# A change to a kernel

A Trainium2 kernel in Tile. Each change is traced through the code before it is run; then its result is given, and at the end why.

## The inputs

From the reference program:

~~~python
D_MODEL = 1024
BATCH = 1
SEQ = 2048
DEPTH = 1
DEC_BATCH = 1
DEC_SEQ = 32
PAST_LEN = 2048
CHUNK = 64
D_MIX = D_MODEL
N_HEADS_ATTN = 8
HEAD_DIM = 64
D_ATTN = N_HEADS_ATTN * HEAD_DIM
D_CONV = D_MIX - D_ATTN
CONV_WIDTH = 3
D_FF = 2816
FFN_CONV_WIDTH = 3
Q_BLOCK = 128
ALPHA = (2 * DEPTH) ** 0.25
BETA = (8 * DEPTH) ** -0.25
LN_EPS = 1e-5
D_IN = 3 * D_ATTN + N_HEADS_ATTN + 3 * D_CONV
SPLITS = [D_ATTN, 2 * D_ATTN, 3 * D_ATTN, 3 * D_ATTN + N_HEADS_ATTN,
          3 * D_ATTN + N_HEADS_ATTN + D_CONV, 3 * D_ATTN + N_HEADS_ATTN + 2 * D_CONV]
kernel_name = "fox_shortconv_convffn_deepnorm_stream_step"
_first_inputs = setup_inputs
_narrow_inputs = setup_inputs
~~~

The reference program's inputs, by name, type and shape:

~~~text
x_prompt: float32 [1, 2048, 1024]
x_sample: float32 [1, 32, 1024]
cache_k: float32 [1, 1, 2048, 8, 64]
cache_v: float32 [1, 1, 2048, 8, 64]
cache_logf: float32 [1, 1, 2048, 8]
state_mix_conv: float32 [1, 1, 2, 512]
state_ffn_conv: float32 [1, 1, 2, 2816]
w_in: float32 [1, 1024, 3080]
b_f: float32 [1, 8]
conv_w: float32 [1, 3, 512]
conv_b: float32 [1, 512]
w_out: float32 [1, 1024, 1024]
ln1_g: float32 [1, 1024]
ln1_b: float32 [1, 1024]
w_up: float32 [1, 1024, 5632]
ffn_conv_w: float32 [1, 3, 2816]
ffn_conv_b: float32 [1, 2816]
w_down: float32 [1, 2816, 1024]
ln2_g: float32 [1, 1024]
ln2_b: float32 [1, 1024]
~~~

## The kernel

This version passes the check below. Parts that the changes do not touch are left out, as marked.

~~~python
from contextlib import ExitStack
import concourse.bass as bass
import concourse.tile as tile
from concourse import mybir
from concourse._compat import with_exitstack
F32 = mybir.dt.float32
F32R = mybir.dt.float32r
BF16 = mybir.dt.bfloat16
AF = mybir.ActivationFunctionType
ALU = mybir.AluOpType
AX = mybir.AxisListType
PSUM = bass.MemoryType.PSUM
DRAM = bass.MemoryType.DRAM
T = 2048
TS = 32
DM = 1024
KD = 8
H = 8
NG = 4
# ... lines 20 to 25 stand in the diff
    return GT + TS if j == 0 else GT
def wide(g):
    return 528 if g == 0 else 512
class Stores:
    def __init__(self, dma):
        self.dma = dma
        self.waiting = []
    def __call__(self, out, in_):
        self.waiting.append((out, in_))
# ... lines 35 to 38 left out
    def take(self, other):
        self.waiting += other.waiting
        other.waiting = []
class Kernel:
# ... lines 43 to 48 left out
    def dma(self, out, in_, eng=None):
        plain = lambda a: a.bitcast(F32) if a.dtype == F32R else a
        (eng or self.nc.sync).dma_start(plain(out), plain(in_))
    def hi(self, out, in_, eng):
# ... lines 53 to 55 left out
        elif eng == "act":
            nc.scalar.copy(out, in_)
        else:
            nc.vector.tensor_copy(out, in_)
    def lo(self, out, in_, hi):
        self.nc.vector.tensor_tensor(out=out, in0=in_, in1=hi.bitcast(F32), op=ALU.subtract)
    def three(self, out, sh, sl, mh, ml, start, stop, **kw):
        mm = self.nc.tensor.matmul
        mm(out, sh, mh, start=start, stop=False, **kw)
        mm(out, sh, ml, start=False, stop=False, **kw)
        mm(out, sl, mh, start=False, stop=stop, **kw)
# ... lines 67 to 90 left out
    def scratch(self, dp):
        t = lambda n, s, d=F32: dp.tile(s, d, name=n)
        self.KS = [t(f"ks{c}", [H, 132, GT]) for c in range(NG)]
        self.VS = [[t(f"vs{c}_{q}", [4, 128, 4, 128]) for q in range(2)] for c in range(NG)]
        self.QH = [t(f"qh{c}", [512, width(c)]) for c in range(NG)]
        self.QL = [t(f"ql{c}", [512, width(c)]) for c in range(NG)]
        self.KSs = [t(f"kss{c}", [H, 132, GT if c < 4 else TS]) for c in range(5)]
        self.VSn = [t(f"vsn{q}", [TS, 4, 128]) for q in range(2)]
        self.MX = [t(f"mx{j}", [4, 128, KD, 128], F32) for j in range(NG)]
        self.MXs = t("mxs", [128, KD, TS], F32)
        self.AX = [t(f"ax{n}", [128, DM], F32) for n in range(16)]
# ... lines 102 to 108 stand in the diff
        for k in range(KD):
            if wide and k >= 2:
                if k % 3 == 2:
                    big = wide.tile([128, 2176], F32, tag="p", bufs=5, name="xw")
                r = big[:, n * ((k + 1) % 3):n * ((k + 1) % 3) + n]
# ... lines 114 to 119 left out
            self.lo(b, r, a)
            self.x.append((a, b))
    def pieces(self, wp):
# ... lines 123 to 125 left out
        self.order = (m(2, 0) + [v0] + m(3, 1) + [v1] + m(4, 5, 8)) * NG + m(6, 7, 9) * NG
        self.wp = wp
        for t, n, b in (("wr", 1056, 2), ("wh", 1152, 3), ("wl", 1152, 3), ("pad", 112, 1)):
            wp.tile([128, n], F32 if t in ("wr", "pad") else F32R, tag=t, bufs=b, name="at" + t)
# ... lines 130 to 132 left out
    def fetch(self, upto):
        wp = self.wp
        for s in range(len(self.halves), min(upto, 2 * len(self.order))):
            src, w = self.order[s // 2]
            cuts = [slice(0, 4)] if s else [slice(0, 1), slice(1, 2), slice(2, 4)]
            r = wp.tile([128, 4, 264], F32, tag="wr", bufs=2, name="wr")[:, :, :w]
            a, b = (wp.tile([128, 1152], F32R, tag=t, bufs=3, name=t)[:, :4 * w].rearrange("p (k c) -> p k c", k=4)
                    for t in ("wh", "wl"))
# ... lines 141 to 150 left out
    def ahead(self):
# ... lines 152 to 154 left out
    def fetch_out(self, upto, tiles=None):
# ... lines 156 to 160 left out
                a, b = (self.wp.tile([128, 1152], F32R, tag=t, bufs=3, name=t)[:, :DM] for t in ("wh", "wl"))
# ... lines 162 to 165 left out
    def product(self, j, w, half, acc):
        sl = slice(128 * half, 128 * half + 128)
        out = []
        for c0, c1 in ([(0, GT)] if j else [(0, 272), (272, 544)]):
            ps = acc()[:, :c1 - c0]
            for k in range(KD):
                (wh, wl), (xh, xl) = w[k], self.x[k]
                self.three(ps, wh[:, sl], wl[:, sl], xh[:, c0:c1], xl[:, c0:c1], k == 0, k == KD - 1)
                if k % 2 and k < KD - 1:
                    yield 1.3 * (c1 - c0) / GT
            out.append((ps, slice(c0, c1)))
        return out
    def outputs(self, banks):
        out = []
        for ps, c in banks:
# ... lines 181 to 186 left out
    def qkv(self, j, pools, acc):
# ... lines 188 to 190 left out
        st = self.stores
# ... lines 192 to 290 left out
        for s in range(6):
            w = self.weights()
            half, what = divmod(s, 3)
            if what < 2:
                for e in range(2):
                    banks = yield from self.product(j, w, e, acc)
# ... lines 297 to 310 left out
    def conv(self, j, half, pools, acc):
# ... lines 312 to 316 left out
        ys = []
        st = self.stores
        for e in range(2):
# ... lines 320 to 327 left out
            banks = yield from self.product(j, w, 0, acc)
# ... lines 329 to 332 left out
            banks = yield from self.product(j, w, 1, acc)
# ... lines 334 to 341 left out
            wd = GT if j else GT + TS + 2
# ... lines 343 to 350 left out
        for e in range(2):
            i, y = 2 * half + e, ys[e]
            st.flush()
            banks = yield from self.product(j, w, e, acc)
# ... lines 355 to 363 left out
        rows, nt = lf.shape[:2]
# ... lines 365 to 368 left out
    def sums(self, ps, s, shift):
        rows, _, nt = s.shape[:3]
        n = ps.shape[1]
        order = [(0, 0)] + [(x, t) for t in range(1, nt) for x in range(2)] + [(1, 0)]
        for m, (x, t) in enumerate(order):
            self.nc.tensor.matmul(ps[:, 128 * t:], s[:, x, t, :], self.tri[:rows, shift:shift + n - 128 * t],
                                  start=(m == 0), stop=(m == len(order) - 1))
    def rows(self, ev, st, c, dst, n):
        a = ev.tile([8, GT + TS], F32R, tag="kh", bufs=2, name="ch")[:, :n]
        b = ev.tile([8, GT + TS], F32R, tag="kl", bufs=2, name="cl")[:, :n]
        self.hi(a, c, "dve")
        self.lo(b, c, a)
        st(dst[:, 128], a)
        st(dst[:, 130], b)
# ... lines 383 to 388 left out
        st = Stores(self.dma)
# ... lines 390 to 407 left out
        st = Stores(self.dma)
# ... lines 409 to 443 left out
        nc.scalar.activation(p, p, AF.Exp, bias=neg, accum_out=tot)
        nc.vector.reciprocal(r, tot)
        nc.gpsimd.tensor_scalar(p, p, r, 1.0, op0=ALU.mult, op1=ALU.mult)
    def attend(self, j, at, mmp, ptp, op):
        nc = self.nc
        st = Stores(self.dma)
        def load(h, j=j):
            q1 = at.tile([128, GT], F32R, tag="q1", bufs=2, name="q1")
            q2 = self.q2[h % 2]
            r = slice(64 * h, 64 * h + 64)
            self.dma(q1, self.QH[j][r, :GT].unsqueeze(1).to_broadcast([64, 2, GT]))
            self.dma(q2[0:64], self.QL[j][r, :GT])
            k1, k2 = [], []
            for c in range(j + 1):
                a = at.tile([128, GT], F32R, tag="k1", bufs=5, name="k1")
                b = at.tile([66, GT], F32R, tag="k2", bufs=5, name="k2")
                self.dma(a, self.KS[c][h, 0:128])
                self.dma(b, self.KS[c][h, 0:132:2])
                k1.append(a)
                k2.append(b)
            return q1, q2, k1, k2
# ... lines 465 to 471 left out
        def scores(h, i, ins):
            q1, q2, k1, k2 = ins
            qs = slice(128 * i, 128 * i + 128)
# ... lines 475 to 478 left out
                s = mmp.tile([128, GT], F32, tag="mm", name=f"s{j}s")[:, :w]
# ... lines 480 to 485 left out
        def values(h, pair, ps, vv):
# ... lines 487 to 489 left out
            def transposed(m):
                last = m == nk // 2 - 1
# ... lines 492 to 507 left out
            for m in range(nk // 2):
                last = m == nk // 2 - 1
# ... lines 510 to 512 left out
                order = [(0, ph), (1, ph), (1, pl), (0, pl)]
                for s, (x, pp) in enumerate(order):
                    kt = 2 * m + x
                    part = last and x == 1
                    oo = o[:, 128:256] if part else o
                    cs = slice(256, 384) if part else slice(256 * x, 256 * x + 256)
# ... lines 519 to 521 left out
            t0 = at.tile([128, 256], F32, tag="ot", bufs=2, name="ot")[:64]
# ... lines 523 to 531 left out
        todo = None
        for h in range(H):
            for pair in range(2):
# ... lines 535 to 545 left out
                todo = values(h, pair, ps, vv)
        yield from todo
        self.stores.take(st)
    def attend_sample(self, qs, ev, at, mmp, ptp):
        nc = self.nc
        self.stores.flush()
        for q in qs:
# ... lines 553 to 556 left out
            for e in range(4):
                bs = slice(32 * e, 32 * e + 32)
# ... lines 559 to 566 left out
                s = mmp.tile([128, GT], F32, tag="mm", name="ss")[:, :w]
# ... lines 568 to 580 left out
            o = mmp.tile([128, 4, 128], F32, tag="mm", name="osm")
            for c in range(5):
# ... lines 583 to 592 left out
                self.lo(pl[:rows, :w], pt[:rows, :w], ph[:rows, :w])
                for b in range(nb):
                    v = ev.tile([128, 4, 128], F32R, tag="vs", bufs=2, name="vvs")[:rows]
                    if c < 4:
# ... lines 597 to 601 left out
                        self.lo(v[:, :, 64:128], f, v[:, :, 0:64])
                    else:
                        self.dma(v, self.VSn[q])
                    bs = slice(128 * b, 128 * b + 128)
                    nc.tensor.matmul(o, ph[:rows, bs], v, start=(c == 0 and b == 0), stop=False)
                    nc.tensor.matmul(o, pl[:rows, bs], v, start=False, stop=(c == 4))
                yield 4
            t0 = at.tile([128, 256], F32, tag="ot", bufs=2, name="ots")[:, :128]
            for e in range(4):
                es = slice(32 * e, 32 * e + 32)
                nc.scalar.copy(t0[es], o[es, e, :])
            t1 = at.tile([128, 256], F32, tag="os", bufs=2, name="oss")[:, :64]
            nc.vector.tensor_tensor(out=t1, in0=t0[:, 0:64], in1=t0[:, 64:128], op=ALU.add)
            pt = ptp.tile([64, 128], F32, tag="pt", name="ptx")
            nc.tensor.transpose(pt, t1, self.ident)
            t2 = at.tile([128, 256], F32, tag="ot", bufs=2, name="ox")[:64, :128]
# ... lines 618 to 632 stand in the diff
        nc.vector.tensor_scalar(v, mv[:, 1:2], EPS, None, op0=ALU.add)
        nc.scalar.sqrt(s, v)
        nc.vector.scalar_tensor_tensor(out=y, in0=y, scalar=mv[:, 0:1], in1=g[:rows], op0=ALU.subtract, op1=ALU.mult)
        nc.vector.reciprocal(r, s)
        nc.vector.tensor_scalar(e, r, r, v, op0=ALU.mult, op1=ALU.mult)
        nc.vector.tensor_scalar(e, e, -0.5, 1.5, op0=ALU.mult, op1=ALU.add)
        nc.vector.tensor_scalar(r, r, e, None, op0=ALU.mult)
        nc.vector.scalar_tensor_tensor(out=out, in0=y, scalar=r, in1=b[:rows], op0=ALU.mult, op1=ALU.add)
    def row(self, n):
        return self.rp.tile([128, 1060], F32, tag="row", bufs=6, name="row")[:, :n]
    def bank(self, pp):
        return pp.tile([128, 2, GT], F32, tag="b", bufs=4, name="b")
    def turn(self, item, ps, st):
        t, x1, rows = item
        pts = []
        for half in range(2):
            pt = ps().rearrange("p (k c) -> p k c", k=4)[:, :, :rows]
            for k in range(4):
                c = GT * half + 128 * k
                self.nc.tensor.transpose(pt[:, k, :], x1[:, c:c + 128], self.ident[:rows, :rows])
            pts.append(pt)
        xt = self.row(DM).rearrange("p (k c) -> p k c", k=KD)[:, :, :rows]
        for half, pt in enumerate(pts):
            self.nc.scalar.copy(xt[:, 4 * half:4 * half + 4], pt)
# ... lines 657 to 659 left out
        elif t < 8:
# ... lines 661 to 668 left out
    def mix(self, ra, sb, pp):
        nc = self.nc
        st = self.mst = Stores(self.dma)
        raw = lambda: ra.tile([128, DM], F32, tag="raw", bufs=3, name="m")
        def load(t, eng=None):
            rows = 128 if t < 16 else TS
            if t < 16:
                m = raw().rearrange("p (k c) -> p k c", k=KD)
                mh, ml = (ra.tile([128, KD, 128], F32R, tag=f"m{x}{t % 2}", bufs=1, name="m" + x) for x in "hl")
            else:
                m = raw().rearrange("p (k c) -> p k c", k=KD)[:, :, :rows]
                r = self.rp.tile([128, 1060], F32R, tag="row", bufs=6, name="ms")[:, :2 * KD * TS]
                r = r.rearrange("p (x k c) -> p x k c", x=2, k=KD)
                mh, ml = r[:, 0], r[:, 1]
            self.dma(m, self.MX[t // 4][t % 4] if t < 16 else self.MXs, eng)
            with self.tc.high_priority(100):
                self.hi(mh, m, "pool")
                self.lo(ml, m, mh)
            return mh, ml, pp.tile([128, DM], F32, tag="mix", bufs=3, name="mix")[:rows]
        def product(ins, half, k):
            mh, ml, ps = ins
            cs = slice(GT * half, GT * half + GT)
            self.three(ps[:, cs], mh[:, k, :], ml[:, k, :], wh[k][:, cs], wl[k][:, cs], k == 0, k == KD - 1)
        def finish(t, ps):
            rows = 128 if t < 16 else TS
            x = self.wp.tile([128, 4, 264], F32, tag="wr", bufs=2, name="x").rearrange("p a b -> p (a b)")[:rows, :DM]
            self.dma(x, self.i["xp"][128 * t:128 * t + 128] if t < 16 else self.i["xs"])
            st.flush()
            y, x1 = self.row(DM)[:rows], self.row(DM)[:rows]
            for _ in self.norm(sb, x1, y, rows, g, be, lambda cs: nc.vector.scalar_tensor_tensor(
                    out=y[:, cs], in0=x[:, cs], scalar=ALPHA, in1=ps[:, cs], op0=ALU.mult, op1=ALU.add)):
                pass
            nc.scalar.mul(y, x1, ALPHA)
            st(self.AX[t] if t < 16 else self.AXs, y)
            return t, x1, rows
        xt = lambda: pp.tile([128, GT], F32, tag="xt", bufs=2, name="pxt")
        first = {16: load(16, nc.scalar)}
        first[0] = load(0, nc.scalar)
        g = ra.tile([128, DM], F32, tag="g1", bufs=1, name="g1")
        be = ra.tile([128, DM], F32, tag="b1", bufs=1, name="b1")
        first[1] = load(1, nc.scalar)
        self.fetch_out(3)
        self.fetch_out(KD, lambda k: [ra.tile([128, DM], F32R, tag=f"wo{x}{k}", bufs=1, name="wo" + x) for x in "hl"])
        ra.tile([128, 64], F32, tag="pad", bufs=1, name="pad")
        wh, wl = zip(*self.out)
# ... lines 714 to 719 left out
        last = None
        for t in [16] + list(range(16)):
# ... lines 722 to 732 left out
            last = finish(t, ins[2])
# ... lines 734 to 737 left out
        self.fw, self.halo, self.state, self.news = t("fw", NF, 4), t("halo", NF, 2), t("state", NF, 2), t("news", NF, 2)
# ... lines 739 to 746 left out
    def split(self, w, src, hi="act"):
        self.hi(w[0], src, hi)
        self.lo(w[1], src, w[0])
    def factors(self, a, b):
        sub = lambda o, x, y: self.nc.vector.tensor_tensor(out=o, in0=x, in1=y, op=ALU.subtract)
        b11, b21, b12, b22 = a[:, 0:4], a[:, 4:8], b[:, 0:4], b[:, 4:8]
        yield "b11", b11
        yield "b21", b21
        yield "b22", b22
        sub(b11, b12, b11)
        yield "t1", b11
        sub(b12, b22, b12)
        yield "t3", b12
        sub(b22, b22, b11)
        yield "t2", b22
        sub(b21, b21, b22)
        yield "t4", b21
    LATE = ("t2", "t3", "t4")
    def pair(self, a, b, cols, st):
        for s, v in self.factors(a, b):
# ... lines 767 to 772 left out
            else:
# ... lines 774 to 776 left out
                self.lo(cols(w[:, 1]), v, cols(w[:, 0]))
    def late(self, s):
        for q in range(2):
            v = self.row(1056).rearrange("p (k c) -> p k c", k=2)
            ks = slice(2 * q, 2 * q + 2)
            self.dma(v, self.TD[s][:, ks])
# ... lines 783 to 795 stand in the diff
                if s in todo:
# ... lines 797 to 803 stand in the diff
        add = lambda o, x, y, op: nc.vector.tensor_tensor(out=o, in0=x, in1=y, op=op)
        part = lambda: self.fp.tile([128, 2, 4, 128], F32R, tag="w", bufs=self.RING, name="wp")
        raw = lambda: self.rp.tile([128, DM], F32, tag="wr", bufs=4, name="wr")
# ... lines 807 to 835 stand in the diff
            return r[:, 0:4], r[:, 4:8], a[:, 0:4], a[:, 4:8]
        def sums(g, f):
            if (g, f) not in S:
                a11, a12, a21, a22 = blocks(g, f)
                s1, s2 = (self.fp.tile([128, 4, 128], F32, tag="s", bufs=2, name="s") for _ in range(2))
                add(s1, a21, a22, ALU.add)
                add(s2, s1, a11, ALU.subtract)
                S[g, f] = s1, s2
            return S[g, f]
        def of(g, f, p):
            a11, a12, a21, a22 = blocks(g, f)
            if p == "p7":
                add(a21, a11, a21, ALU.subtract)
            if p == "p3":
                add(a12, a12, sums(g, f)[1], ALU.subtract)
            return {"p1": lambda: a11, "p2": lambda: a12, "p4": lambda: a22, "p7": lambda: a21, "p3": lambda: a12,
                    "p5": lambda: sums(g, f)[0], "p6": lambda: sums(g, f)[1]}[p]()
        def item(g, f, p):
            v = of(g, f, p)
# ... lines 855 to 862 stand in the diff
        for p, v in (("p1", a11), ("p2", a12)):
            w = as_part(self.rp.tile([128, DM], F32R, tag="wr", bufs=4, name="w" + p))
            self.split([w[:, 0], w[:, 1]], v)
            self.W[0, 0, p] = w
        yield
        w = as_part(self.rp.tile([128, 1060], F32R, tag="row", bufs=6, name="wp5"))
        low = self.row(GT).rearrange("p (a b) -> p a b", a=4)
        add(low, a21, a22, ALU.add)
        self.split([w[:, 0], w[:, 1]], low)
        self.W[0, 0, "p5"] = w
        self.held = 3
        yield
        for g in range(2):
            for f in range(NF + 1):
                todo = ["p1", "p6", "p5", "p2", "p7"] if f else ["p1", "p2", "p5", "p6", "p7"]
                if g == 0 and f == 0:
                    todo = todo[3:]
                elif f < NF:
                    while ("u", g, f) not in R:
                        yield
                    yield 1
                    item(g, f, todo.pop(0))
                if f:
# ... lines 886 to 919 stand in the diff
        while self.cost and most and self.held + self.cost <= self.RING:
            self.held += self.cost
            self.cost = next(self.made, 0)
            most -= 1
    def up(self, g, eb, pp, starts=()):
        nc = self.nc
        n = wide(g)
        cuts = [(0, 264), (264, 528)] if g == 0 else [(0, 512)]
        add = lambda o, x, y, op=ALU.add: nc.vector.tensor_tensor(out=o, in0=x, in1=y, op=op)
        starts = list(starts)
        def bank():
            ps = self.bank(pp)
            return ps[:, :, :264] if g == 0 else ps[:, 0]
        def product(ps, f, p, s, start):
            w, x = self.W.pop((g, f, p)), self.X[s][g]
            for b, (c0, c1) in enumerate(cuts):
                out = ps[:, b] if g == 0 else ps
                for k in range(4):
                    self.three(out, w[:, 0, k], w[:, 1, k], x[:, 0, k, c0:c1], x[:, 1, k, c0:c1],
                               start and k == 0, k == 3, skip_group_check=not start)
            self.held -= 1
        def parts(ps, to, h, off, samples):
            prompt = to[:, off:off + 2 * GT]
            if g:
                return [(ps.rearrange("p (q c) -> p q c", q=4),
                         prompt.rearrange("p (q h c) -> p q h c", q=4, h=2)[:, :, h])]
            return [(ps[:, :, 0:256].rearrange("p b (q c) -> p b q c", q=2),
                     prompt.rearrange("p (b q h c) -> p b q h c", b=2, q=2, h=2)[:, :, :, h]),
                    (ps[:, :, 256:264], to[:, samples + 16 * h:samples + 16 * h + 16].rearrange("p (b c) -> p b c", b=2))]
        w = 2 * GT + (TS + 2 if g == 0 else 0)
        live = {}
        def p1(f):
# ... lines 952 to 960 stand in the diff
        def p2(f):
            e = bank()
            product(e, f, "p2", "b21", True)
            with self.tc.high_priority(60):
                for s, o in parts(e, live[f][1], 0, 2, 2 * GT + 4):
                    add(o, s, o)
        def p6(f):
            a, gt = live[f][:2]
            product(a, f, "p6", "t2", False)
            with self.tc.high_priority(60):
                for s, o in parts(a, gt, 1, 2, 2 * GT + 4):
                    nc.scalar.copy(o, s)
        def p5(f):
            live[f][3] = c = bank()
            product(c, f, "p5", "t1", True)
        def p7(f):
            a, gt, val, c = live[f]
            product(a, f, "p7", "t3", False)
            with self.tc.high_priority(60):
                for s, o in parts(a, val, 1, 0, 2 * GT):
                    nc.scalar.copy(o, s)
            with self.tc.high_priority(60):
                for s, o in parts(c, val, 1, 0, 2 * GT):
                    add(o, s, o)
        def p4(f):
            a, gt, val, c = live[f]
            product(a, f, "p4", "t4", False)
            with self.tc.high_priority(60):
                for s, o in parts(a, val, 0, 0, 2 * GT):
                    nc.scalar.copy(o, s)
        def p3(f):
            a, gt, val, c = live[f]
            product(c, f, "p3", "b22", False)
# ... lines 994 to 1009 stand in the diff
            nc.scalar.activation(z, z, AF.Silu)
        def close(f):
            a, gt, val, z = live.pop(f)
# ... lines 1013 to 1019 stand in the diff
                steps.append(lambda: p1(f))
            if f:
                steps += [lambda: p4(f - 1), lambda: p3(f - 1)]
            late = f == 0
            if f < NF:
                steps += [lambda: p2(f)] if late else [lambda: p6(f)]
            if f:
                steps.append(lambda: taps(f - 1))
            if f < NF:
                steps.append(lambda: p5(f))
            if f:
                steps.append(lambda: gate(f - 1))
            if f < NF:
                steps += [lambda: p6(f)] if late else [lambda: p2(f)]
            if f:
                steps.append(lambda: close(f - 1))
            if f < NF:
                steps.append(lambda: p7(f))
            for s in steps:
# ... lines 1039 to 1045 stand in the diff
            self.dma(self.o["ffns"], self.news)
# ... lines 1047 to 1119 stand in the diff
        tc, nc = self.tc, self.nc
        with ExitStack() as top:
            cp = top.enter_context(tc.tile_pool(name="const", bufs=1))
            self.constants(cp)
            self.scratch(top.enter_context(tc.tile_pool(name="scratch", bufs=1, space=DRAM)))
            wst = ExitStack()
            wpool = lambda nm, **kw: wst.enter_context(tc.tile_pool(name=nm, **kw))
            with ExitStack() as st:
# ... lines 1128 to 1132 left out
                acon.tile([128, 48], F32, tag="pad", bufs=1, name="pad")
                ev.tile([128, 16], F32, tag="pad", bufs=1, name="pad")
# ... lines 1135 to 1143 left out
                mmp = pool("mm", 4, space=PSUM)
                ptp = pool("pt", 3, space=PSUM)
                op = pool("op", 1, space=PSUM)
                acc = lambda: mmp.tile([128, GT], F32, tag="mm", name=f"pm")
                qkv = lambda j: self.qkv(j, pools, acc)
                conv = lambda j, half: self.conv(j, half, pools, acc)
                sample = lambda q: self.attend_sample([q], ev, at, mmp, ptp)
# ... lines 1151 to 1154 left out
                merge([(114, [attend(2)]), (150, [qkv(3), together([(44, [sample(0)]), (48, [conv(3, 0)])])])])
                merge([(165, [attend(3)]), (178, [conv(0, 1), together([(44, [sample(1)]), (60, [conv(1, 1), conv(2, 1)])]), conv(3, 1)])])
# ... lines 1157 to 1165 left out
            self.W, self.made, self.held, self.cost = {}, self.left(), 0, None
            right = lambda st: lambda nm, **kw: opened(st)(nm, side="right", **kw)
            with ExitStack() as st:
                pool = right(st)
                last = self.mix(pool("mix"), pool("norm1"), opened(st)("mixp", space=PSUM))
# ... lines 1171 to 1182 stand in the diff
                self.mst.flush()
            def norms():
                self.dma(self.g2, self.i["ln2_g"].to_broadcast([128, DM]))
                self.dma(self.b2, self.i["ln2_b"].to_broadcast([128, DM]))
            lates = [lambda s=s: self.late(s) for s in self.LATE]
            self.up(0, fp, pp, lates[:1] + [self.more] + lates[1:] + [turn, norms])
            self.down(0, fp, pp)
            self.up(1, fp, pp)
            self.down(1, fp, pp)
def together(streams):
    state = [[0.0, total, iter(gens), None] for total, gens in streams]
    while state:
        s = min(state, key=lambda s: s[0] / max(s[1], 1))
        try:
            if s[3] is None:
                s[3] = next(s[2])
            cost = next(s[3])
            s[0] += cost
            yield cost
        except StopIteration:
            try:
                s[3] = next(s[2])
            except StopIteration:
                state.remove(s)
def merge(streams):
    for _ in together(streams):
        pass
def layout(a):
# ... lines 1211 to 1215 left out
    tiles = lambda m: m.reshape(KD, 128, -1).transpose(1, 0, 2)
# ... lines 1217 to 1220 left out
    mm = [two(q, 0), two(q, 1), two(k, 0), two(k, 1)]
# ... lines 1222 to 1225 left out
    state = lambda s, n: s.reshape(2, n, 128).transpose(2, 1, 0)
# ... lines 1227 to 1266 left out
def kernel(**inputs):
# ... lines 1268 to 1272 left out
    ins = {n: nc.dram_tensor(f"in_{n}", x.shape, mybir.dt.from_np(x.dtype), kind="ExternalInput").ap()
# ... lines 1274 to 1280 left out
    state = lambda m: m.reshape(1, 1, 2, -1)
# ... lines 1282 to 1295 left out
~~~

## The check

Each version is built for the chip and then run in the instruction-level simulator with its race detector on. The run must end, and the outputs must be finite and agree with the reference within bounds. A version can fail by a data race, a semaphore race, a deadlock, NaN or inf, wrong values, a read of memory that it has not written, or a refusal by the build. The simulator fills memory that was never written with NaN and refuses most reads of bytes that still belong to an earlier tile. Tile gives a tile its slot at its first write; tiles of one tag take their slots in the order in which the code first writes them, while other ready work may be reordered; a deadlock over slots is found when the kernel is built. The race detector takes semaphore waits and drains, with what follows from them, as order. Queue order serves between TensorE's matmuls and transposes, except in the row-tile case below; on another engine it does not order a compute instruction's write after an earlier compute instruction's read, whatever the distance. It also counts as data races, when nothing orders them, two engines on one PSUM bank and 32-partition quadrant, reads included; two matmuls from different row tiles of one tiling mode into one bank and quadrant; and two Pool instructions in which different Q7 cores both read or both write the same 16 partitions, the cores being counted from each operand's start partition. A wait on an engine's compute instruction covers its earlier compute instructions. Most reads of SBUF or PSUM bytes last written under another tensor's name are refused, padding included.

## Change 1, to the kernel above

~~~diff
--- before.py
+++ after.py
@@ -20,6 +20,8 @@
 GT = 512
 FF = 2816
 NF = 22
+NK = 11
+PAIRED = [f // 2 + NK * (f % 2) for f in range(NF)]
 ALPHA = 2.0 ** 0.25
 EPS = 1e-5
 def width(j):
@@ -102,7 +104,10 @@
         self.AXs = t("axs", [TS, DM], F32)
         self.XT = t("xt", [KD, 128, 2, GT], F32)
         self.TD = {n: t("td" + n, [128, 4, wide(0)], F32) for n in self.LATE}
-        self.ACT = [[t(f"act{g}_{f}", [128, 2 * wide(g)], F32) for f in range(NF)] for g in range(2)]
+        self.V = [[[t(f"v{n}{g}_{k}", [128, c], F32) for n, c in (("a", 1024), ("b", 1024), ("s", 1024), ("d", 512))]
+                   for k in range(NK)] for g in range(2)]
+        self.VM = t("vm", [128, NF, TS], F32)
+        self.TW = [t(f"tw{k}", [128, 4, GT], F32) for k in range(NK)]
     def load_x(self, j, xp, wide=None):
         n = width(j)
         self.x = []
@@ -618,15 +623,16 @@
             nc.vector.tensor_copy(t2, pt)
             for e in range(4):
                 self.dma(self.MXs[64 * (e % 2):64 * (e % 2) + 64, 2 * q + e // 2, :], t2[:, 32 * e:32 * e + 32])
-    def norm(self, sp, out, y, rows, g, b, parts):
-        nc = self.nc
-        st = sp.tile([128, 2, 6], F32, tag="st", bufs=2, name="st")[:rows]
+    def norm(self, sp, out, y, rows, g, b, parts, order=(0, 1), deep=2):
+        nc = self.nc
+        st = sp.tile([128, 2, 6], F32, tag="st", bufs=deep, name="st")[:rows]
+        for c in order:
+            cs = slice(GT * c, GT * c + GT)
+            if parts:
+                parts(cs)
+            nc.vector.bn_stats(st[:, c, :], y[:, cs])
+            yield
         mv = sp.tile([128, 2], F32, tag="mv", bufs=2, name="mv")[:rows]
-        for c in range(2):
-            cs = slice(GT * c, GT * c + GT)
-            parts(cs)
-            nc.vector.bn_stats(st[:, c, :], y[:, cs])
-        yield
         nc.vector.bn_aggr(mv, st.rearrange("p a b -> p (a b)"))
         w = sp.tile([128, 4], F32, tag="sw", bufs=2, name="sw")[:rows]
         v, s, r, e = (w[:, c:c + 1] for c in range(4))
@@ -783,13 +789,15 @@
             self.split([self.X[s][0][:, x, ks] for x in range(2)], v)
     def build(self):
         for k in range(4):
-            r = self.row(1024).rearrange("p (r c) -> p r c", r=2)
-            q = self.row(1024).rearrange("p (r c) -> p r c", r=2)
+            r = self.fp.tile([128, 1060], F32, tag="z", bufs=1, name="r")[:, :2 * GT].rearrange("p (r c) -> p r c", r=2)
+            q = [self.fp.tile([128, 4, 128], F32, tag="s", bufs=2, name="q").rearrange("p a b -> p (a b)")
+                 for _ in range(2)]
             self.dma(r, self.XT[k])
-            self.dma(q, self.XT[k + 4])
+            for x in range(2):
+                self.dma(q[x], self.XT[k + 4][:, x])
             yield
             sub = lambda o, x, y: self.nc.vector.tensor_tensor(out=o, in0=x, in1=y, op=ALU.subtract)
-            b11, b12, b21, b22 = r[:, 0], r[:, 1], q[:, 0], q[:, 1]
+            b11, b12, b21, b22 = r[:, 0], r[:, 1], q[0], q[1]
             src = {"b11": b11, "b21": b21, "b22": b22, "t1": b11, "t3": b12, "t2": b22, "t4": b21}
             todo = {"t1": (b12, b11), "t3": (b22, b12), "t2": (b22, b11), "t4": (b21, b22)}
             for s in self.SETS:
@@ -797,7 +805,26 @@
                     sub(src[s], *todo[s])
                 self.split([self.X[s][1][:, x, k] for x in range(2)], src[s])
                 yield
-    DOWN = [[[0, 1, 2], [3, 4, 5], [6, 7, 16]], [[8, 9, 10, 11], [12, 13, 14, 15]]]
+    DOWN = ("p2", "p1", "p5", "p6", "p3", "p7", "p4")
+    def steps(self, g):
+        out = []
+        sample = iter(range(NF if g == 0 else 0))
+        for p in self.DOWN:
+            for k in range(NK):
+                out.append(("d", g, p, k))
+                for f in [f for f, _ in zip(sample, range((0, 3, 3, 3, 3, 2)[min(k, 5)]))]:
+                    out.append(("s", f))
+        return out
+    def sources(self, g, p, k):
+        wd = lambda r, c: self.i["w_down"][128 * (k + NK * r):128 * (k + NK * r) + 128, GT * c:GT * c + GT]
+        a, b, s, d = self.V[g][k]
+        tw = self.TW[k]
+        half = lambda v, h: v.rearrange("p (q h c) -> p q h c", q=4, h=2)[:, :, h]
+        return {"p1": (half(a, 0), wd(0, 0)), "p7": (half(a, 1), tw[:, 1]),
+                "p2": (half(b, 0), wd(1, 0)), "p4": (half(b, 1), tw[:, 2]),
+                "p5": (s[:, 0:GT].rearrange("p (q c) -> p q c", q=4), tw[:, 0]),
+                "p6": (s[:, GT:].rearrange("p (q c) -> p q c", q=4), tw[:, 3]),
+                "p3": (d.rearrange("p (q c) -> p q c", q=4), wd(1, 1))}[p]
     RING = 9
     def left(self):
         nc = self.nc
@@ -807,29 +834,34 @@
         loads = []
         for g in range(2):
             loads += [("u", g, f) for f in range(NF)]
-            loads += [("d", g, gi, f) for gi in range(len(self.DOWN[g])) for f in range(NF)]
+            loads += self.steps(g)
         R = {}
         def load(key):
-            r, a = raw(), raw()
+            r = raw()
             if key[0] == "u":
-                f = key[2]
+                a = raw()
+                f = PAIRED[key[2]]
                 self.dma(r, self.i["w_g"][f].rearrange("p a b -> p (a b)"))
                 self.dma(a, self.i["w_val"][f].rearrange("p a b -> p (a b)"))
+                R[key] = r, a
+            elif key[0] == "s":
+                f = key[1]
+                self.dma(r, self.i["w_down"][128 * f:128 * f + 128])
+                R[key] = r
             else:
-                _, g, gi, f = key
-                tiles = self.DOWN[g][gi]
-                n = 128 * len([t for t in tiles if t < 16])
-                t0 = 128 * (tiles[0] - 8 * g)
-                self.dma(r, self.i["w_down"][128 * f:128 * f + 128])
-                self.dma(a[:, :n], self.ACT[g][f][:, t0:t0 + n])
-                if 16 in tiles:
-                    self.dma(a[:, n:n + TS], self.ACT[g][f][:, 2 * GT:])
-            R[key] = r, a
+                x, w = self.sources(*key[1:])
+                self.dma(r[:, :GT].rearrange("p (q c) -> p q c", q=4), x)
+                self.dma(r[:, GT:], w)
+                R[key] = r
         queue = iter(loads)
-        def more():
-            k = next(queue, None)
-            if k:
-                load(k)
+        ahead = [next(queue)]
+        free = [4]
+        def more(n=0):
+            free[0] += n
+            while ahead[0] and free[0] >= (2 if ahead[0][0] == "u" else 1):
+                free[0] -= 2 if ahead[0][0] == "u" else 1
+                load(ahead[0])
+                ahead[0] = next(queue, None)
         S = {}
         def blocks(g, f):
             r, a = (x.rearrange("p (a b) -> p a b", a=8) for x in R["u", g, f])
@@ -855,8 +887,9 @@
             w = part()
             self.split([w[:, 0], w[:, 1]], v)
             self.W[g, f, p] = w
-        self.more = more
+        self.more = lambda: more(2)
         as_part = lambda w: w[:, :DM].rearrange("p (x a b) -> p x a b", x=2, a=4)
+        free[0] -= 2
         more()
         yield
         a11, a12, a21, a22 = blocks(0, 0)
@@ -886,34 +919,33 @@
                     for p in ("p4", "p3"):
                         yield 1
                         item(g, f - 1, p)
-                    more()
                     R.pop(("u", g, f - 1))
                     S.pop((g, f - 1))
+                    more(2)
                 if f < NF:
                     for p in todo:
                         yield 1
                         item(g, f, p)
-            for gi, tiles in enumerate(self.DOWN[g]):
-                n = 128 * len([t for t in tiles if t < 16])
-                for f in range(NF):
-                    yield 3
-                    if (gi, f) != (0, 0):
-                        more()
-                    r, a = R.pop(("d", g, gi, f))
+            if g == 0:
+                sm = []
+            for key in self.steps(g):
+                if key[0] == "s" and not len(sm):
+                    m = raw()[:, :NF * TS].rearrange("p (f c) -> p f c", f=NF)
+                    self.dma(m, self.VM)
+                    for q in range(2):
+                        v = self.fp.tile([128, DM], F32R, tag="yx", bufs=2, name="sm")[:, :NK * 2 * TS]
+                        v = v.rearrange("p (f x c) -> p f x c", f=NK, x=2)
+                        self.split([v[:, :, 0], v[:, :, 1]], m[:, NK * q:NK * q + NK])
+                        sm += [v[:, f] for f in range(NK)]
+                yield 2
+                r = R.pop(key)
+                parts = []
+                for h in range(2):
                     v = part().rearrange("p x a b -> p x (a b)")
-                    if 16 in tiles:
-                        self.split([v[:, 0, :n], v[:, 1, :n]], a[:, :n])
-                        self.split([v[:, 0, n:n + TS], v[:, 0, n + TS:n + 2 * TS]], a[:, n:n + TS])
-                    else:
-                        self.split([v[:, 0, :n], v[:, 1, :n]], a[:, :n])
-                    ws = []
-                    for h in range(2):
-                        w = part().rearrange("p x a b -> p x (a b)")
-                        self.split([w[:, 0], w[:, 1]], r[:, GT * h:GT * h + GT])
-                        ws.append(w)
-                    self.W["d", g, gi, f] = v, ws
-            if g == 0:
-                more()
+                    self.split([v[:, 0], v[:, 1]], r[:, GT * h:GT * h + GT])
+                    parts.append(v)
+                self.W[key] = (sm[key[1]], parts) if key[0] == "s" else parts
+                more(1)
     def refill(self, most=100):
         if self.cost is None:
             self.cost = next(self.made)
@@ -952,9 +984,9 @@
             a, gt, val = bank(), self.row(1060), self.row(2 * n)
             live[f] = [a, gt, val, None]
             product(a, f, "p1", "b11", True)
-            nc.vector.tensor_copy(gt[:, 0:2], self.halo[:, f])
+            nc.vector.tensor_copy(gt[:, 0:2], self.halo[:, PAIRED[f]])
             if g == 0:
-                nc.vector.tensor_copy(gt[:, 2 * GT + 2:2 * GT + 4], self.state[:, f])
+                nc.vector.tensor_copy(gt[:, 2 * GT + 2:2 * GT + 4], self.state[:, PAIRED[f]])
             with self.tc.high_priority(60):
                 for s, o in parts(a, gt, 0, 2, 2 * GT + 4):
                     nc.scalar.copy(o, s)
@@ -994,16 +1026,16 @@
             with self.tc.high_priority(60):
                 for s, o in parts(c, gt, 1, 2, 2 * GT + 4):
                     add(o, s, o)
-            nc.vector.tensor_copy(self.halo[:, f], gt[:, 2 * GT:2 * GT + 2])
+            nc.vector.tensor_copy(self.halo[:, PAIRED[f]], gt[:, 2 * GT:2 * GT + 2])
             if g == 0:
-                nc.vector.tensor_copy(self.news[:, f], gt[:, 2 * GT + TS + 2:2 * GT + TS + 4])
+                nc.vector.tensor_copy(self.news[:, PAIRED[f]], gt[:, 2 * GT + TS + 2:2 * GT + TS + 4])
             z = eb.tile([128, 1060], F32, tag="z", bufs=1, name="z")[:, :w]
             live[f][3] = z
-            nc.scalar.activation(z, gt[:, 0:w], AF.Identity, bias=self.fw[:, f, 3:4], scale=self.fw[:, f, 0:1])
+            nc.scalar.activation(z, gt[:, 0:w], AF.Identity, bias=self.fw[:, PAIRED[f], 3:4], scale=self.fw[:, PAIRED[f], 0:1])
         def taps(f):
             a, gt, val, z = live[f]
             for tap in (1, 2):
-                nc.vector.scalar_tensor_tensor(out=z, in0=gt[:, tap:tap + w], scalar=self.fw[:, f, tap:tap + 1],
+                nc.vector.scalar_tensor_tensor(out=z, in0=gt[:, tap:tap + w], scalar=self.fw[:, PAIRED[f], tap:tap + 1],
                                                in1=z, op0=ALU.mult, op1=ALU.add)
         def gate(f):
             z = live[f][3]
@@ -1013,7 +1045,42 @@
             add(val[:, :2 * GT], val[:, :2 * GT], z[:, :2 * GT], ALU.mult)
             if g == 0:
                 add(val[:, 2 * GT:], val[:, 2 * GT:], z[:, 2 * GT + 2:], ALU.mult)
-            self.dma(self.ACT[g][f], val)
+                self.dma(self.VM[:, PAIRED[f]], val[:, 2 * GT:])
+            if f % 2:
+                sums(f // 2, self.even_val, val)
+            else:
+                self.even_val = val
+        pool = lambda o, x, y, op: nc.gpsimd.tensor_tensor(out=o, in0=x, in1=y, op=op)
+        extra = lambda: eb.tile([128, DM], F32, tag="yx", bufs=2, name="yx")
+        later = []
+        def after(n, fn):
+            later.append([n, fn])
+        def sums(k, va, vb):
+            half = lambda v, h: v[:, :2 * GT].rearrange("p (q h c) -> p q h c", q=4, h=2)[:, :, h]
+            a, b, c, d = self.V[g][k]
+            a11, a21, a12, a22 = half(va, 0), half(va, 1), half(vb, 0), half(vb, 1)
+            self.dma(b, vb[:, :2 * GT])
+            ss = extra()
+            s1, s2 = (ss[:, GT * x:GT * x + GT].rearrange("p (q c) -> p q c", q=4) for x in range(2))
+            pool(s1, a21, a22, ALU.add)
+            pool(a21, a11, a21, ALU.subtract)
+            pool(s2, s1, a11, ALU.subtract)
+            pool(a12, a12, s2, ALU.subtract)
+            after(3, lambda: self.dma(a, va[:, :2 * GT]))
+            after(3, lambda: self.dma(c, ss))
+            after(5, lambda: self.dma(d.rearrange("p (q c) -> p q c", q=4), a12))
+        def weight_sums(x):
+            k, cs = x // 2, slice(256 * (x % 2), 256 * (x % 2) + 256)
+            t = extra().rearrange("p (b c) -> p b c", b=4)
+            for r in range(2):
+                rows = 128 * (k + NK * r)
+                self.dma(t[:, 2 * r:2 * r + 2],
+                         self.i["w_down"][rows:rows + 128].rearrange("p (h c) -> p h c", h=2)[:, :, cs])
+            pool(t[:, 0], t[:, 1], t[:, 0], ALU.subtract)
+            pool(t[:, 1], t[:, 3], t[:, 1], ALU.subtract)
+            pool(t[:, 3], t[:, 3], t[:, 0], ALU.subtract)
+            pool(t[:, 2], t[:, 2], t[:, 3], ALU.subtract)
+            after(4, lambda: self.dma(self.TW[k][:, :, cs], t))
         for f in range(NF + 1):
             steps = []
             if f < NF:
@@ -1039,7 +1106,16 @@
                 s()
                 if starts:
                     starts.pop(0)()
+                for x in later:
+                    x[0] -= 1
+                for x in [x for x in later if not x[0]]:
+                    later.remove(x)
+                    x[1]()
                 self.refill()
+            if g == 0 and 0 < f:
+                weight_sums(f - 1)
+        for x in later:
+            x[1]()
         if g:
             self.dma(self.o["ffnp"], self.halo)
         else:
@@ -1047,73 +1123,119 @@
     def down(self, g, sb, pp):
         nc = self.nc
         build = self.build() if g == 0 else iter(())
-        for gi, tiles in enumerate(self.DOWN[g]):
-            rows = lambda t: 128 if t < 16 else TS
-            n = 128 * len([t for t in tiles if t < 16])
-            banks = {}
-            last = g == 1 and gi == 1
-            head = 2 if gi == 0 else 0
-            tail = 3 if last else 2
-            def add(t, f):
-                v, ws = self.W["d", g, gi, f]
-                if t not in banks:
-                    banks[t] = self.bank(pp)
-                ah, al = v[:, 0], v[:, 1]
-                start, stop = f == 0, f == NF - 1
-                for h in range(2):
-                    wh, wl = ws[h][:, 0], ws[h][:, 1]
-                    ps = banks[t][:, h]
-                    if t < 16:
-                        ts = slice(128 * tiles.index(t), 128 * tiles.index(t) + 128)
-                        self.three(ps, ah[:, ts], al[:, ts], wh, wl, start, stop)
-                    else:
-                        steps = [(2 * TS, wh), (TS, wl)]
-                        for rr, ww in (reversed(steps) if stop else steps):
-                            nc.tensor.matmul(ps[:rr], ah[:, n:n + rr], ww,
-                                             start=start and rr > TS, stop=stop and rr > TS)
-            def free(f):
-                self.W.pop(("d", g, gi, f))
-                self.held -= 3
+        spare = lambda: sb.tile([128, DM], F32, tag="yx", bufs=2, name="y")
+        self.K = {}
+        y = {}
+        todo = []
+        def residual(t, tile):
+            y[t] = tile[:128 if t < 16 else TS]
+            self.dma(y[t], self.AX[t] if t < 16 else self.AXs)
+        def finish(t, order):
+            rows = 128 if t < 16 else TS
+            norm = self.norm(sb, y[t], y[t], rows, self.g2, self.b2, None, order, 6)
+            yield from norm
+            self.dma(self.o["y"][128 * t:128 * t + 128] if t < 16 else self.o["ys"], y[t])
+            y.pop(t)
+        def work():
+            while todo:
+                try:
+                    next(todo[0])
+                    return
+                except StopIteration:
+                    todo.pop(0)
+        def take(s, h, c):
+            def of(q):
+                o = y[8 * g + 2 * q + h][:, GT * c:GT * c + GT]
+                with self.tc.high_priority(60):
+                    nc.vector.tensor_tensor(out=o, in0=self.K[s][q], in1=o, op=ALU.add)
+            return of
+        def banks():
+            b = [self.bank(pp) for _ in range(2)]
+            return [b[q // 2][:, q % 2] for q in range(4)]
+        def sample(f):
+            m, ws = self.W.pop(("s", f))
+            start, stop = f == 0, f == NF - 1
+            both = m.rearrange("p x c -> p (x c)")
+            for h in range(2):
+                steps = [(2 * TS, both, 0), (TS, m[:, 0], 1)]
+                for rr, mm, x in (reversed(steps) if stop else steps):
+                    nc.tensor.matmul(small[:rr, h], mm, ws[h][:, x], start=start and x == 0, stop=stop and x == 0)
+            self.held -= 2
+            self.refill()
+        def product(p, s, start, each, head=0, tail=0):
+            if start:
+                self.K[s] = banks()
+            def add(q, k):
+                v, w = self.W["d", g, p, k]
+                qs = slice(128 * q, 128 * q + 128)
+                self.three(self.K[s][q], v[:, 0, qs], v[:, 1, qs], w[:, 0], w[:, 1],
+                           start and k == 0, k == NK - 1, skip_group_check=not start)
+            def free(k):
+                self.W.pop(("d", g, p, k))
+                self.held -= 2
                 self.refill()
-            for t in tiles:
-                for f in range(head):
-                    add(t, f)
-            for f in range(head):
-                free(f)
-            for f in range(head, NF - tail):
-                for t in tiles:
-                    add(t, f)
-                free(f)
-                if gi:
+                work()
+                if p != "p2":
                     next(build, None)
-            todo = iter(())
-            for t in tiles:
-                for f in range(NF - tail, NF):
-                    add(t, f)
-                if t == tiles[-1]:
-                    for f in range(NF - tail, NF):
-                        free(f)
-                m = rows(t)
-                y = self.row(DM)[:m]
-                self.dma(y, self.AX[t] if t < 16 else self.AXs)
-                ps = banks[t].rearrange("p a b -> p (a b)")
-                def total(cs, t=t, m=m, y=y, ps=ps):
-                    if t == 16:
-                        lo = self.row(GT)[:TS]
-                        nc.scalar.copy(lo, ps[TS:2 * TS, cs])
-                        nc.vector.tensor_tensor(out=y[:, cs], in0=lo, in1=y[:, cs], op=ALU.add)
-                    nc.vector.tensor_tensor(out=y[:, cs], in0=ps[:m, cs], in1=y[:, cs], op=ALU.add)
-                def close(t=t, m=m, y=y, total=total):
-                    norm = self.norm(sb, y, y, m, self.g2, self.b2, total)
-                    next(norm)
-                    yield
-                    next(norm, None)
-                    self.dma(self.o["y"][128 * t:128 * t + 128] if t < 16 else self.o["ys"], y)
-                c = close()
-                next(c)
-                next(todo, None)
-                todo = c
-            next(todo, None)
+            for q in range(4):
+                for k in range(head):
+                    add(q, k)
+            for k in range(NK - tail):
+                if k >= head:
+                    for q in range(4):
+                        add(q, k)
+                if k >= head - 1:
+                    for x in range(head if k == head - 1 else 1):
+                        free(k - (head - 1 - x) if k == head - 1 else k)
+                        if p == "p2" and g == 0:
+                            while [w for w in self.W if w[0] == "s"]:
+                                sample(min(w[1] for w in self.W if w[0] == "s"))
+            for q in range(4):
+                for k in range(NK - tail, NK):
+                    add(q, k)
+                if q == 3:
+                    for k in range(NK - tail, NK):
+                        free(k)
+                each(q)
+        if g == 0:
+            small = self.bank(pp)
+        for q in range(4):
+            residual(8 * g + 2 * q, self.row(DM))
+        product("p2", "b", True, take("b", 0, 0), head=2)
+        if g == 0:
+            residual(16, self.row(DM))
+            low = self.row(DM)[:TS]
+            for h in range(2):
+                cs = slice(GT * h, GT * h + GT)
+                nc.scalar.copy(low[:, cs], small[TS:2 * TS, h])
+                nc.vector.tensor_tensor(out=y[16][:, cs], in0=small[:TS, h], in1=y[16][:, cs], op=ALU.add)
+            nc.vector.tensor_tensor(out=y[16], in0=low, in1=y[16], op=ALU.add)
+            todo.append(finish(16, (0, 1)))
+        product("p1", "a", True, take("a", 0, 0), head=2 if g == 0 else 0)
+        for q in range(4):
+            residual(8 * g + 2 * q + 1, self.row(DM) if q < 2 else spare())
+        product("p5", "b", True, take("b", 1, 1))
+        product("p6", "a", False, take("a", 0, 1))
+        product("p3", "b", False, take("b", 0, 1))
+        todo += [finish(8 * g + 2 * q, (0, 1)) for q in range(4)]
+        product("p7", "a", False, take("a", 1, 1), tail=2)
+        ends = [finish(8 * g + 2 * q + 1, (1, 0)) for q in range(4)]
+        firsts = iter(ends)
+        def first():
+            for e in firsts:
+                next(e)
+                yield
+        todo.append(first())
+        last = take("a", 1, 0)
+        def end(q):
+            last(q)
+            next(ends[q])
+            if q:
+                for _ in ends[q - 1]:
+                    pass
+        product("p4", "a", False, end, head=2, tail=4)
+        for _ in ends[3]:
+            pass
         for _ in build:
             pass
     def run(self):
@@ -1171,12 +1293,13 @@
             wst.close()
             self.fp = fp = right(top)("feed")
             pp = opened(top)("feedp", space=PSUM)
+            fp.tile([128, DM], F32, tag="yx", bufs=2, name="yx")
             fp.tile([128, 1060], F32, tag="z", bufs=1, name="z")
             fp.tile([128, 4, 128], F32, tag="s", bufs=2, name="s")
             self.refill()
             self.open_sets(fp, self.LATE)
             self.g2, self.b2 = (fp.tile([128, DM], F32, name=nm) for nm in ("g2", "b2"))
-            fp.tile([128, 176], F32, tag="pad", bufs=1, name="pad")
+            fp.tile([128, 112], F32, tag="pad", bufs=1, name="pad")
             def turn():
                 ps = self.bank(pp)
                 self.turn(last, lambda it=iter(range(2)): ps[:, next(it)], self.mst)
~~~

### Trace

1. Hunks in order.
- Adds `NK` and `PAIRED`.
- Replaces the DRAM `ACT` by `V`, `VM` and `TW`.
- `norm` becomes a two-yield generator with `order` and `deep` (tag "st").
- `build` moves to tags "z" and "s".
- `DOWN` becomes seven Winograd products, with `steps` and `sources`.
- `left` counts "wr" slots in `free[0]`, splits samples into two "yx" tiles `sm`, and builds two "w" parts per key.
- `up` indexes halo, state, news and fw by `PAIRED`, writes `VM` and `V`, and builds `TW`.
- `down` is rewritten over PSUM tag "b", with a bank pair `small`.
- `run` declares "yx" and shrinks the pad.

2. PAIRED: f=0→0, f=1→11, f=2→1, f=20→10, f=21→21. It is a permutation of 0..21. `load` uses `PAIRED[key[2]]`, and p1, p3 and taps index the same way. A pair (2k, 2k+1) holds feature blocks k and k+11, which match the `wd(0, .)` and `wd(1, .)` rows. This is consistent.

3. Winograd algebra. With A blocks, `s1=a21+a22`, `s2=s1-a11`, a21←a11-a21, a12←a12-s2. For weights, t0 = b12-b11, t1 = b22-b12, t3 = b22-t0, t2 = b21-t3. `sources` pairs p5 (s1) with tw[0], p6 (s2) with tw[3], p7 with tw[1], p4 (a22) with tw[2], and p3 with b22. Bank sums: a = p1, +p6, +p7, +p4; b = p2 alone, then p5, then +p3. C11 = p1+p2; C12 = p1+p6+p5+p3; C22 = p1+p6+p7+p5; C21 = p1+p6+p7+a22·(b21-t3). With t4 = b21-t3 the last sign is plus. The `take` calls agree: a and b to (0,0), b(p5) to (1,1), a(p6) to (0,1), b(p5+p3) to (0,1), a(p7) to (1,1), a(p4) to (1,0). The algebra closes.

4. V writes. `self.dma(b, vb...)` is traced before a12 is changed by `pool`, so b carries the original a12 and a22. Row a is stored after a21 has become a11-a21, which p7 wants. GpSimd operands here are all SBUF rows, so no PSUM rule is touched.

5. `steps(0)`: `sample = iter(range(22))`, and `zip(sample, range((0, 3, 3, 3, 3, 2)[min(k, 5)]))`. How does zip end? It draws from its first argument before it finds the second exhausted. At k=0 it draws 0, then range(0) stops it, so 0 is lost. At k=1 it yields 1,2,3 and loses 4. At k=2: 5,6,7, loses 8. At k=3: 9,10,11, loses 12. At k=4: 13,14,15, loses 16. At k=5: 17,18, loses 19. At k=6: 20,21, then the iterator is empty. Blocks 0,4,8,12,16,19 never become keys. `loads` and the generator call the same function, so no KeyError arises.

6. Consequence in `sample(f)`: `start = f == 0` is never true. The first matmul into `small` is f=1 without start. The Trainium skill's PSUM page says such a matmul adds where a written-bit is still set and overwrites where it is clear. `small` takes a slot of tag "b" whose columns 0..263 were written by `up`, so it adds to an earlier tile's contents. Even without that, six of 22 blocks are missing from the sample output. This is a certain fault, met in `down(0)`.

7. When is `VM` read? In `left`, `self.dma(m, self.VM)` runs when the first "s" key is reached, before that key's `yield 2`. So it is traced in the same `next` call that builds ("d", 0, "p2", 1). `refill` admits an item when `held + cost <= 9`. The build order near the end is p6(21), p5(21), p2(21), p7(21), p4(21), p3(21), d0, d1. After the p6(21) step of `up(0)` the unused items are p5, p2, p7, p4, p3 = 5 parts. d0 makes 7, d1 makes 9, and 9 ≤ 9 is admitted. d1's body runs, then key ("s", 1) is taken and the VM load is traced.

8. When is `VM` written? `close(f)` does `self.dma(self.VM[:, PAIRED[f]], val[:, 2 * GT:])`. In the f=21 trip the steps are p1(21), p4(20), p3(20), p6(21), taps(20), p5(21), gate(20), p2(21), close(20), p7(21). close(20) follows the p6(21) refill by five steps, and close(21) comes in the f=22 trip. So columns 10 and 21 of `VM` have no writer traced when the whole of it is loaded. Could the refill be late? Even two steps later, after p5(21), the sum is smaller, so admission is only easier. `("u", 0, 21)` was loaded one pass ahead, and trip NF has no bare `yield`. The `most=100` limit does not bind either.

9. Does anything order those writes first? Dependencies follow trace order, so the later writes must wait for the earlier read. The load therefore always sees two `[128, 32]` blocks never written, because the `VM` scratch has no other writer.

10. Slots at that point. m is an extra "wr" tile outside `free`; the four ahead are s1, s2, s3 and d2. The splits of s1 need only "w" slots freed by p5(21) and p2(21), so its "wr" slot comes free without m. The "yx" slots of `sm` last until the samples are done. sums(10), weight_sums(20) and weight_sums(21) wait for them. The p2 pass needs only `b`, stored without `ss`, so no cycle shows.

11. PSUM in `down`. `small` plus K["b"] is three slots and K["a"] needs two, so its second tile waits for `small` or a tile of K["b"], which are read right after p2 and at its end. This resolves. `norm` with `deep` 6 covers four pending ends. Growth in "feed" is 8192 bytes less 256; the total cannot be formed.

12. Weighing. Two certain faults stand. The VM load in `left` precedes its last two writers and is met first, at the end of `up(0)`. The zip loss comes later in `down(0)`, and its unstarted accumulation also touches another tile's bytes. The forecast is a refused read of never-written DRAM. A NaN report or wrong sample values is the less likely label.

Verdict before the run: it reads memory that it has not written, or goes out of bounds (chance of passing: 3 in 100).

### Result

The version produced NaN or inf.

~~~text
NonfiniteError: vm_206 has 8192 nan elements, 9.090909090909092%
~~~

## Trying a fix

Steps 7 to 9 found it: `vm_206` is `VM`, 128 × 22 × 32 elements; 8192 are its blocks 10 and 21, one eleventh. The load must follow `close(21)`. The second fault, in steps 5 and 6, needs `zip` to draw from `range` first.

~~~diff
--- before.py
+++ after.py
@@ -813,5 +813,5 @@
             for k in range(NK):
                 out.append(("d", g, p, k))
-                for f in [f for f, _ in zip(sample, range((0, 3, 3, 3, 3, 2)[min(k, 5)]))]:
+                for f in [f for _, f in zip(range((0, 3, 3, 3, 3, 2)[min(k, 5)]), sample)]:
                     out.append(("s", f))
         return out
@@ -864,4 +864,5 @@
                 ahead[0] = next(queue, None)
         S = {}
+        self.vm_done = False
         def blocks(g, f):
             r, a = (x.rearrange("p (a b) -> p a b", a=8) for x in R["u", g, f])
@@ -931,4 +932,6 @@
             for key in self.steps(g):
                 if key[0] == "s" and not len(sm):
+                    while not self.vm_done:
+                        yield
                     m = raw()[:, :NF * TS].rearrange("p (f c) -> p f c", f=NF)
                     self.dma(m, self.VM)
@@ -1047,4 +1050,5 @@
                 add(val[:, 2 * GT:], val[:, 2 * GT:], z[:, 2 * GT + 2:], ALU.mult)
                 self.dma(self.VM[:, PAIRED[f]], val[:, 2 * GT:])
+                self.vm_done = f == NF - 1
             if f % 2:
                 sums(f // 2, self.even_val, val)
~~~

The bare `yield` makes `refill` stop and ask again, so the load is traced in the refill after `close(21)`, behind all 22 writes. Blocks 0 to 21 then all become keys, and f=0 starts `small`. New risk: `weight_sums(21)` now waits for the `sm` slots of "yx", but the p2 pass needs no `TW`, while `sums(10)` comes before `sm`. The extra "wr" tile waits only for the first sample's split. A cycle over slots looks unlikely. Chance of passing: 82 in 100.

The patched version passed the check.

The run confirms that the patched version builds, ends and agrees with the reference; it was not run on a chip. The gate on `vm_done` cures the load order, and swapping the arguments of `zip` keeps all 22 sample blocks. Neither edit was tested alone. The patch gives up an overlap: the `VM` load, and the building of the first sample parts behind it, now wait in trace order for `close(21)`. The wait of `weight_sums(21)` for the `sm` slots was not a new risk: step 10 already has it, together with the waits of `sums(10)` and `weight_sums(20)`, which the patch removes because these two now come before `sm`.

## Why change 1 failed

Tile takes its dependencies from trace order: a write traced after a read waits for that read, so no schedule can bring the missing columns in first. The simulator's NaN fill shows the gap. Before the change each `ACT[g][f]` was a tensor of its own, written in one piece.

The second fault has its own rule: `zip` draws from its first argument before it finds the second exhausted, and a shared iterator does not get that item back.

A chip would be harmed too: the load would fetch whatever DRAM held there, and the sample rows would be wrong (not run).

The trace in hindsight. Step 12's forecast, "a refused read of never-written DRAM", missed the form: the run reported NaN, the label that it ranked as less likely.

Steps 7 to 9 decided the case and hold on recount: the parts come to 5, 7 and 9, and columns 10 and 21 are without a traced writer. The message gives only the tensor and the amount; that it is these two columns is derived from the code.

The zip loss in steps 5 and 6 also holds on recount: 0, 4, 8, 12, 16 and 19 are dropped. The patched version draws from the range first. The failing run stopped at the NaN, so the effect of the loss was not seen by itself. Step 11 left the space total open; the patched version adds no tile, and it was built. Its growth figure for "feed" was too small: it left out the four further "st" tiles, of 48 bytes a partition each before padding, that `deep` 6 adds in `down`.

To carry over. When a generator that runs ahead loads a whole DRAM scratch tensor written piece by piece, count how far its ring lets it advance and check that the last writer is traced first. When `zip` shares an iterator across calls, check which argument it draws from first.
